# A change to a kernel

A Trainium2 kernel in raw Bass. Each change is traced through the code before it is run; then its result is given, and at the end why.

## The inputs

From the reference program:

~~~python
D_MODEL = 1024
BATCH = 1
SEQ = 256
DEPTH = 2
N_EVEN = (DEPTH + 1) // 2
N_ODD = DEPTH // 2
NORM_EPS = 1e-6
SSD_HEAD_DIM = 64
SSD_HEADS = 16
SSD_GROUPS = 2
SSD_HEADS_PER_GROUP = SSD_HEADS // SSD_GROUPS
SSD_STATE = 128
SSD_CHUNK = 128
CONV_WIDTH = 4
D_SSM = SSD_HEADS * SSD_HEAD_DIM
CONV_DIM = D_SSM + 2 * SSD_GROUPS * SSD_STATE
GLA_HEADS = 4
GLA_KEY_DIM = D_MODEL // 2
GLA_VAL_DIM = D_MODEL
GLA_HEAD_K = GLA_KEY_DIM // GLA_HEADS
GLA_HEAD_V = GLA_VAL_DIM // GLA_HEADS
GLA_GATE_RANK = 16
GLA_GATE_NORM = 16.0
GLA_CHUNK = 64
IN_SIZES = (D_SSM, CONV_DIM, SSD_HEADS, GLA_KEY_DIM, GLA_KEY_DIM, GLA_VAL_DIM, GLA_VAL_DIM, GLA_GATE_RANK)
IN_COLS = sum(IN_SIZES)
MIX_WIDTH = D_SSM + GLA_VAL_DIM
MLA_HEADS = 16
MLA_NOPE = 64
MLA_ROPE = 32
MLA_V = 64
MLA_Q_RANK = 384
MLA_KV_RANK = 256
ROPE_THETA = 10000.0
ATTN_BLOCK = 128
FFN_HIDDEN = -(-(8 * D_MODEL) // (3 * 256)) * 256
N_RET_HEADS = 4
RET_HEAD_DIM = 128
RET_WIDTH = N_RET_HEADS * RET_HEAD_DIM
def setup_inputs(seed=0):
    out = dict(first_inputs(seed))
    for name, value in second_inputs(seed + 1).items():
        if name != "x":
            out[name + "_2"] = value
    return out
def setup_inputs(seed=0):
    import zlib
    import numpy as np
    out = dict(_drawn_inputs(seed))
    spreads = {}
    factors = {'ssd_norm': 3.811,
     'gla_gk_b': 2.731,
     'gla_norm': 6.016,
     'mix_norm_odd': 8.0,
     'q_lora_norm': 8.0,
     'kv_lora_norm': 8.0,
     'q_nope_norm': 8.0,
     'q_rope_norm': 8.0,
     'k_nope_norm': 8.0,
     'k_rope_norm': 8.0,
     'ffn_norm': 2.72,
     'ret_norm_g_2': 31.237,
     'pool_scale_2': 22.693,
     'conv_b_pw1_2': 31.591,
     'conv_b_dw_2': 46.308,
     'conv_ln_g_2': 108.736,
     'conv_ln_b_2': 200.0,
     'conv_b_pw2_2': 200.0,
     'mixer_norm_g_2': 2.877,
     'ffn_norm_g_2': 8.0}
    for name, (base, spread) in spreads.items():
        noise = np.random.default_rng([zlib.crc32(name.encode()), seed]).standard_normal(out[name].shape)
        drawn = base * np.exp(spread * noise) if base else spread * noise
        out[name] = jnp.asarray(drawn.astype(out[name].dtype))
    for name, factor in factors.items():
        out[name] = (out[name] * factor).astype(out[name].dtype)
    return out
~~~

## The kernel

This version passes the check below. Parts that the changes do not touch are left out, as marked.

~~~python
from contextlib import ExitStack
import numpy as np
import concourse.bass as bass
from concourse import mybir
F32 = mybir.dt.float32
F32R = mybir.dt.float32r
I32 = mybir.dt.int32
U32 = mybir.dt.uint32
ALU = mybir.AluOpType
ACT = mybir.ActivationFunctionType
AX = mybir.AxisListType.X
P = 128
# ... lines 13 to 64 left out
def chunk_numbers():
    seen, out = {}, {}
    for n, part in enumerate(PLAN):
        i = seen.get(part[0], 0)
# ... lines 69 to 83 left out
class Tally:
# ... lines 85 to 91 left out
    def sig(self, key, *names, by=1):
        n = self.count.get(key, 0) + by
# ... lines 94 to 98 left out
    def at(self, name):
        return self.value.get(name, (None, 0))
# ... lines 101 to 108 left out
class Ring:
    def __init__(self, spots):
        self.over = tuple(range(8))
        self.turn = 0
        self.tenant = {}
        self.kept = set()
        self.spots = spots
    def take(self, name, bank=None, keep=False):
        if bank is None:
            while self.over[self.turn % len(self.over)] in self.kept:
                self.turn += 1
            bank = self.over[self.turn % len(self.over)]
            self.turn += 1
        gone = self.tenant.get(bank)
        self.tenant[bank] = name + ".gone"
        self.spots[name] = bank
        if keep:
            self.kept.add(bank)
        return bank, gone
class Room:
    def __init__(self, arena):
        self.arena, self.at = arena, 0
    def __call__(self, n, *shape):
        a = self.arena[:, self.at:self.at + n]
        self.at += n
        assert self.at <= self.arena.shape[1], self.at
        return cut(a, *shape) if shape else a
def cut(ap, a, b=None):
    if b is None:
        return ap.rearrange("p (a b) -> p a b", a=a)
    return ap.rearrange("p (a b c) -> p a b c", a=a, b=b)
def bc(ap, shape, axis):
    return ap.unsqueeze(axis).to_broadcast(shape)
def f32(ap):
    return ap.bitcast(F32)
class SsdTiles:
    def __init__(self, arena):
        room = Room(arena)
        self.xbc = room(12 * 259, 12)
        self.xs = room(2048, 2)
        self.bt = room(256, 2)
        self.zs, self.gs, self.v = room(2048, 2), room(2048, 2), room(2048, 2)
        self.q, self.k, self.X, self.U = (room(1024) for _ in range(4))
        self.kend = room(1024, 2)
        self.S = room(1536, 2, 3)
        self.sT = room(1024)
        self.xdte = room(1024)
        self.M = room(1536, 3)
        self.pv = room(1024, 2)
        self.cb4 = room(128)
        self.glT = room(256)
        small = room(32 * 14)
        self.w2 = room(512)
        a = 12 * 259 + 2304 + 2048
        self.acc = cut(arena[:, a:a + 3072], 12)
        self.xdt = cut(arena[:, 0:2048], 2)
        (self.dtr, self.nabs, self.u, self.w1, self.lw, self.dm, self.e0, self.dt, self.a, self.ea, self.acol,
         self.eac, self.dec) = [small[:, 32 * i:32 * i + 32] for i in range(13)]
class FfnTiles:
    def __init__(self, arena):
        self.gr, self.ur = arena[:, 0:512], arena[:, 512:1024]
        self.sg = cut(arena[:, 1024:2048], 2)
        self.hh = cut(arena[:, 2048:3072], 2)
        self.dg, self.rb = arena[:, 3072:3328], arena[:, 3328:3584]
        self.rb2 = bc(self.rb, [P, 2, 256], 1)
class MlaTiles:
    def __init__(self, arena):
        room = Room(arena)
        self.c1 = room(NC1)
        self.cq = room(1344, 2)
        self.qt = room(3072, 2, 16)
        self.kf = room(3072, 2, 16)
        self.v = room(2048, 2)
        self.o = room(2048, 2)
        self.qT = room(4096, 16)
        self.kT = room(4096, 16)
        self.Sb = [room(512) for _ in range(3)]
        self.PT = [room(512) for _ in range(2)]
        self.sqb = [room(512) for _ in range(2)]
        self.stats = room(32 * 4)
        self.kr = room(64, 2)
        self.tabs = [room(32, 2) for _ in range(8)]
        self.maskadd = self.c1[:, 0:256]
        self.cos, self.sin = cut(self.c1[:, 256:288], 2), cut(self.c1[:, 288:320], 2)
        self.cosq, self.sinq = room(64, 2), room(64, 2)
        a = 320 + 1344 + 6144
        self.swap = arena[:, a:a + 1024].rearrange("p (t h e) -> p t h e", t=2, h=16)
class RetTiles:
    def __init__(self, arena):
        room = Room(arena)
        self.c2 = room(NC2)
        room(2048)
        self.q, self.k, self.v, self.g, self.u, self.tq, self.tk = (room(1024, 2) for _ in range(7))
        self.qT, self.kT = room(1024, 4), room(1024, 4)
        self.Ms = room(1024, 2)
        self.kd, self.sta = room(512), room(512)
        self.tmp = room(512)
        self.pw = room(512)
        self.yT = room(1024, 4)
        self.cs, self.sn = room(128, 2), room(128, 2)
        self.ang, self.kk = room(128), room(128)
        self.ps = room(4)
        self.bst = room(48)
        self.mv = room(16)
        self.pi = self.ps[:, 0:2].bitcast(I32)
    def cst(self, name):
        a, n = C2[name]
        return self.c2[:, a:a + n]
ON_PE = (7, 8, 8, 8, 8, 9, 13, 18)
ON_POOL = (7, 8, 7, 8, 7, 8, 7, 3)
ON_DVE = tuple(30 - a - b for a, b in zip(ON_PE, ON_POOL))
FIRST = (10, 7, 7, 7, 7, 7, 6, 15)
DIAG0 = tuple(sum(ON_PE[:i]) for i in range(8))
NX = 12
AHEAD = 1
class ConfTiles:
    def __init__(self, arena):
        room = Room(arena)
        self.rows = room(1024)
        self.up = room(8 * 286, 8)
        self.cv = room(2048, 8)
        self.dn = room(2048, 2)
        self.sg = room(512, 2)
        self.bst = room(24)
        self.mv = room(4)
        self.part = room(256 * 3, 3)
        self.prod = room(256 * NX, NX)
        self.diag = room(2048 * len(DIAG_LOADS), 16 * len(DIAG_LOADS))
SSD_UNITS = [(c, g, hh) for c in range(2) for g in range(2) for hh in range(2)]
MLA_BLOCKS = [("q", 0, 16, 32, 64), ("q", 0, 8, 64, 0), ("q", 8, 8, 64, 0), ("k", 0, 8, 64, 0), ("k", 8, 8, 64, 0),
              ("v", 0, 8, 64, 0), ("v", 8, 8, 64, 0)]
MLA_ROUNDS = [x for h in range(0, 16, 4) for x in ((0, h, 4), (1, h, 2), (1, h + 2, 2))]
KV_SLOTS = (8, 9, 10, 11, 0)
def build(nc, d_x, d_ws, d_cols, d_c0, d_c1, d_c2, d_gkw2, d_poolw, d_rows, d_pos, d_diag, d_out):
    ctx = ExitStack()
    with ctx:
        def sb(name, shape, dt=F32):
            return ctx.enter_context(nc.sbuf_tensor(name, shape, dt))
        raw = sb("raw", [P, NR, CH])
        whi = sb("whi", [P, NH, CH], F32R)
        wlo = sb("wlo", [P, NH, CH], F32R)
        both = sb("both", [P, SLOTS, 512], F32R)
        ahi, alo = both[:, :, 0:256], both[:, :, 256:512]
        xt = sb("xt", [P, 2, 1024])
        cols = sb("cols", [P, NCOL])
        c0 = sb("c0", [P, NC0])
        st = sb("st", [P, 256])
        arena_at = nc.sbuf_base
        arena = sb("arena", [P, 24700])
        ahead = nc.alloc_sbuf_tensor_at("ahead", [P, 13312], F32R, offset=arena_at + 4 * 7808)
        early, a = {}, 0
        for n in EARLY:
            w = PLAN[n][2] * PLAN[n][4]
            early[n] = [ahead[:, a + i * w:a + i * w + w] for i in range(2)]
            a += 2 * w
        banks = [ctx.enter_context(nc.psum_tensor(f"pb{i}", [P, 512], F32)) for i in range(8)]
        keys = [f"{e}.{s}" for e in ("pe", "act", "dve", "pool") for s in STAGES]
        keys += ["act.hi", "dve.lo"] + [f"sp.raw{i}" for i in range(NR)] + [f"sp.{n}" for n in LOADS] + ["sp.out"]
        tally = Tally({k: ctx.enter_context(nc.semaphore("s_" + k.replace(".", "_"))) for k in keys})
        sig, at, last = tally.sig, tally.at, tally.last
        spots = {}
        ssd, ffn, mla, ret, conf = (T(arena) for T in (SsdTiles, FfnTiles, MlaTiles, RetTiles, ConfTiles))
        final_g = arena[:, 6144:7168]
        final_x = cut(arena[:, 4096:6144], 2)
        ones = c0[:, C0["ones"][0]:C0["ones"][0] + 128]
        ident = c0[:, 0:128]
        UM = c0[:, C0["U"][0]:C0["U"][0] + 128]
        gmask = c0[:, C0["gmask"][0]:C0["gmask"][0] + 128].bitcast(U32)
        reset = c0[:, C0["reset"][0]:C0["reset"][0] + 256]
        mhalf = st[:, 128:129]
# ... lines 279 to 286 left out
        def bank(name):
            return banks[spots.get(name, 0)]
# ... lines 289 to 341 left out
        def pe_program(e):
# ... lines 343 to 664 left out
            def mla_stage():
# ... lines 666 to 674 left out
                def project(bi):
                    kind, h0, nh, d, o0 = MLA_BLOCKS[bi]
                    kk, base = (3, 0) if kind == "q" else (2, 3)
                    n = CHUNK["w_uq", bi] if kind == "q" else CHUNK["w_ukv", (bi - 3) // 2]
                    wh, wl = weights(n)
                    cc = 512 if bi in (4, 6) else 0
                    for t in range(2):
                        b = claim(f"pj{bi}.{t}")
                        for k in range(kk):
                            if bi in (0, 3) and t == 0:
# ... lines 685 to 688 left out
                        fin = t == 1 and (kind == "q" or bi in (4, 6))
                        m.then_inc(*sig(key, f"pjm{bi}.{t}", *([f"done{n}"] if fin else [])))
                def turn_heads(hp):
                    for name, src in (("q", T.qt), ("k", T.kf)):
                        b = claim(f"{name}t{hp}")
                        e.wait_ge(*at("heads.rope" if name == "q" else "k.rope"))
                        e.wait_ge(*at(f"heads{hp // 4}"))
# ... lines 696 to 734 left out
                for bi in range(1, 6):
                    project(bi)
# ... lines 737 to 760 left out
            def ret_stage():
# ... lines 762 to 789 left out
                def values():
                    for t in range(2):
                        b = claim(f"bi{t}", keep=True)
# ... lines 793 to 922 left out
        def act_program(e):
# ... lines 924 to 932 left out
            def own():
                e.wait_ge(*last("act"))
# ... lines 935 to 1142 left out
            def mla_stage():
# ... lines 1144 to 1168 left out
                def values(bi):
                    for t in range(2):
                        e.wait_ge(*at(f"pjm{bi}.{t}"))
                        run(key, f"pj{bi}.{t}.gone", T.v[:, t, 512 * bi - 2560:512 * bi - 2048], bank(f"pj{bi}.{t}")[:, :],
                            ACT.Copy, scale=st[:, 10 + t:11 + t])
                    tally.value[f"mla.v{bi - 5}"] = at(f"pj{bi}.1.gone")
                for bi in range(5):
                    for t in range(2):
                        i = 2 * bi + t
                        e.wait_ge(*at(f"pjm{bi}.{t}"))
                        if i == 0:
                            own()
                        if bi in (0, 3):
                            e.wait_ge(*at("mla.rkv" if bi else "mla.rq"))
                        if i >= 2:
                            e.wait_ge(*at(f"red{i - 2}"))
                        a = (8 if bi < 3 else 10) + t
                        run(key, f"hsq{i}", T.sqb[t], bank(f"pj{bi}.{t}")[:, :], ACT.Square, scale=st[:, a:a + 1])
                        if i:
                            root(key, i - 1)
                    if bi == 0:
# ... lines 1190 to 1193 left out
                def turn_heads(hp):
                    e.wait_ge(*at(f"qT{hp}"))
                    run(key, f"qh{hp}", T.qT[0:96, 2 * hp:2 * hp + 2, :], cut(bank(f"qt{hp}")[0:96, :], 2), ACT.Copy,
                        scale=col("qfull", 0, 1, 96))
                    tally.value[f"qt{hp}.gone"] = at(f"qh{hp}")
# ... lines 1199 to 1235 left out
            def root(key, i):
                bi, (kind, h0, nh, d, o0) = i // 2, MLA_BLOCKS[i // 2]
# ... lines 1238 to 1363 left out
        def dve_program(e):
            def own():
                e.wait_ge(*last("dve"))
# ... lines 1367 to 1374 left out
            def tt(key, names, out, a, b, op):
                e.tensor_tensor(out, a, b, op).then_inc(*sig(key, *names))
# ... lines 1377 to 1387 left out
            def sum_squares(key, s, t):
                e.wait_ge(*at(f"sq{s}.{t}1"))
                tt(key, [f"ss{s}.{t}"], st[:, 4 + t:5 + t], st[:, 2 * t:2 * t + 1], st[:, 2 * t + 1:2 * t + 2], ALU.add)
# ... lines 1391 to 1406 left out
            def residual(key, s, t, part=range(2)):
                for c in part:
                    e.wait_ge(*at(f"sum{s}.{t}{c}"))
                    v = xt[:, t, half(c)]
                    tt(key, [f"x{s + 1}.{t}{c}"], v, v, bank(f"out{s}.{t}{c}")[:, :], ALU.add)
# ... lines 1412 to 1423 left out
            def ssd_stage():
# ... lines 1425 to 1441 left out
                def conv(j):
                    for w in range(3):
                        for ft in (2 * j, 2 * j + 1):
                            e.wait_ge(*at(f"cvd{ft}" if w else f"acc{ft}"))
                            stt(key, ["conv", f"cvd{ft}"], T.acc[:, ft, :], T.xbc[:, ft, w:w + 256],
                                col("conv_w", 12 * w + ft), T.acc[:, ft, :], ALU.mult, ALU.add)
# ... lines 1448 to 1457 left out
                def masked(n):
# ... lines 1459 to 1471 left out
                    tt(key, [f"masked{n}"], cut(m, 4), cut(m, 4), bc(T.cb4, [P, 4, 128], 1), ALU.mult)
                def add_y(c, g):
                    gsl = half(g)
                    if c == 1:
# ... lines 1476 to 1478 left out
                        tt(key, [f"off{g}.gone"], cut(tmp, 8), cut(bank(f"off{g}")[:, :], 8),
                           bc(T.eac[:, 16 + 8 * g:24 + 8 * g], [P, 8, 64], 2), ALU.mult)
                        own()
                        tt(key, [], T.xs[:, 1, gsl], T.xs[:, 1, gsl], tmp, ALU.add)
                    e.wait_ge(*at(f"y{4 * c + 2 * g + 1}"))
                    own()
                    tt(key, [f"Y{c}{g}", f"Y{c}{g}.gone"], T.xs[:, c, gsl], T.xs[:, c, gsl], bank(f"Y{c}{g}")[:, :],
                       ALU.add)
                def states(h):
# ... lines 1488 to 1494 left out
                    stt(key, [f"stB{h}.gone"], s_[:, 1, :], s_[:, 0, :], T.dec[:, 4 * h + 1:4 * h + 2],
                        bank(f"stB{h}")[:, 0:256], ALU.mult, ALU.add)
                    own()
                    stt(key, [f"S{h}", f"stA{h}.gone"], s_[:, 2, :], s_[:, 1, :], T.dec[:, 4 * h + 2:4 * h + 3],
                        bank(f"stA{h}")[:, 256:512], ALU.mult, ALU.add)
# ... lines 1500 to 1507 left out
                for j in range(6):
                    lo(3 + j)
                    conv(j)
                    if j == 0:
                        e.wait_ge(*at("glT"))
                        for t in range(2):
                            tt(key, ["glT.gone"], T.dtr[:, 16 * t:16 * t + 16], bank("glT")[:, 32 * t + 16:32 * t + 32],
                               col("dt_bias", 0, 16), ALU.add)
                        own()
                        stt(key, ["nabs"], T.nabs, T.dtr, -1.0, T.dtr, ALU.mult, ALU.min)
                    if j == 1:
                        e.wait_ge(*at("u"))
                        ts(key, ["w1"], T.w1, T.u, 1.0, ALU.add)
# ... lines 1521 to 1525 left out
                        tt(key, [], T.dm, T.dm, T.e0, ALU.add)
                        own()
                        recip(key, [], T.dm)
                    if j == 2:
                        e.wait_ge(*at("lw"))
                        own()
                        tt(key, [], T.lw, T.lw, T.e0, ALU.add)
# ... lines 1533 to 1537 left out
                        stt(key, [], T.dt, T.dtr, 0.0, T.lw, ALU.max, ALU.add)
                        e.wait_ge(*at("ea"))
                        own()
                        stt(key, ["a"], cut(T.a, 2), cut(T.dt, 2), -1.0, bc(T.ea[:, 0:16], [P, 2, 16], 1), ALU.mult,
# ... lines 1542 to 1545 left out
                    if j == 4:
# ... lines 1547 to 1551 left out
                        ts(key, ["U2"], T.U, T.U, 1.0, ALU.add)
# ... lines 1553 to 1556 left out
                for i in range(4):
                    lo(9 + i)
                    if i == 0:
                        own()
                        for h in range(4):
                            hs = slice(256 * h, 256 * h + 256)
                            e.tensor_tensor_scan(T.X[:, hs], reset, T.U[:, hs], 0.0, ALU.mult, ALU.add).then_inc(
# ... lines 1564 to 1566 left out
                for t in range(2):
                    e.wait_ge(*at(f"xs{t}1.gone"))
                    tt(key, ["xdt"], cut(T.xdt[:, t, :], 16), cut(T.xs[:, t, :], 16),
                       bc(T.dt[:, 16 * t:16 * t + 16], [P, 16, 64], 2), ALU.mult)
                    own()
                    tt(key, [], cut(T.xs[:, t, :], 16), cut(T.xs[:, t, :], 16),
                       bc(col("d_skip", 0, 16), [P, 16, 64], 2), ALU.mult)
# ... lines 1574 to 1644 left out
                        i = 8 + 2 * c + g
                        ts(key, ["ys"], T.zs[:, c, half(g)], T.zs[:, c, half(g)], st[:, i:i + 1], ALU.mult)
                for j in range(7):
                    lo(CHUNK["w_out", 0] + j + 2)
                    if j < 6:
                        turn(j + 2)
            def ffn_stage(f):
                s, key = 2 * f + 1, f"dve.ffn{f}"
                def add_halves(name, out):
                    for i in range(2):
                        v = out[:, 256 * i:256 * i + 256]
                        e.wait_ge(*at(f"{name}.{i}.fix"))
                        tt(key, [f"{name}.{i}.gone"], v, v, bank(f"{name}.{i}")[:, 0:256], ALU.add)
                opening(key, s, "ffn_norm" if f < 2 else "ffn_norm_g", 8 * (f % 2), CHUNK[f"up{f}", 0])
                for j in range(12):
                    if j < 11:
                        if j > 1:
                            lo(CHUNK[f"gate{f}", j] + 2)
                        add_halves(f"f{f}.g{j}", ffn.gr)
                        if j == 0:
                            e.wait_ge(*at(f"r{s}"))
                            for t in range(2):
                                ts(key, [f"f{f}.dg"], ffn.dg[:, 128 * t:128 * t + 128], ident, st[:, 4 + t:5 + t], ALU.mult)
                            lo(CHUNK[f"gate{f}", 0] + 2)
                            e.wait_ge(*at(f"f{f}.rb.gone"))
                        own()
                        tt(key, [f"f{f}.g{j}"], cut(ffn.gr, 2), cut(ffn.gr, 2), ffn.rb2, ALU.mult)
                        lo(CHUNK[f"up{f}", j] + 2)
                        add_halves(f"f{f}.u{j}", ffn.ur)
                        own()
                        tt(key, [], cut(ffn.ur, 2), cut(ffn.ur, 2), ffn.rb2, ALU.mult)
                        e.wait_ge(*at(f"f{f}.s{j}"))
                        if j >= 2:
                            e.wait_ge(*at(f"f{f}.hhi{j - 2}.1"))
                        own()
                        tt(key, [f"f{f}.h{j}"], ffn.hh[:, j % 2, :], ffn.sg[:, j % 2, :], ffn.ur, ALU.mult)
                        if j < 10:
                            lo(CHUNK[f"down{f}", j - 1] + 2 if j else CHUNK[f"gate{f}", 1] + 2)
                        for i in range(2):
                            slot = 8 + (2 * j + i) % 4
                            e.wait_ge(*at(f"f{f}.hhi{j}.{i}"))
                            tt(key, [f"f{f}.hlo{j}.{i}"], alo[:, slot, :], ffn.hh[:, j % 2, 256 * i:256 * i + 256],
                               f32(ahi[:, slot, :]), ALU.subtract)
                        for n in EARLY:
                            if EARLY[n] == CHUNK[f"up{f}", j] + 3:
                                lo(n)
                    if j == 10:
                        lo(CHUNK[f"down{f}", 9] + 2)
                if f > 1:
                    lo(CHUNK[f"down{f}", 10] + 2)
                    residual(key, s, 0)
                    if f == 3:
                        sum_squares(key, 8, 0)
                    residual(key, s, 1)
            def mla_stage():
                key, T = "dve.mla", mla
                n0 = CHUNK["w_dqkv", 0]
                opening(key, 2, "mix_norm_odd", 0, n0 + 1)
                e.wait_ge(*at("in.c1"))
                for i, (tab, a) in enumerate(((T.cos, 0), (T.sin, 16), (T.cos, 16), (T.sin, 0))):
                    tt(key, ["tabs"], T.tabs[4 + i], tab, bc(col("k_rope_norm", a, 16), [P, 2, 16], 1), ALU.mult)
                tt(key, [], T.cosq[:, :, 0:16], T.cos, bc(col("q_rope_norm", 0, 16), [P, 2, 16], 1), ALU.mult)
                tt(key, [], T.cosq[:, :, 16:32], T.cos, bc(col("q_rope_norm", 16, 16), [P, 2, 16], 1), ALU.mult)
                stt(key, [], T.sinq[:, :, 0:16], T.sin, -1.0, bc(col("q_rope_norm", 16, 16), [P, 2, 16], 1), ALU.mult, ALU.mult)
                tt(key, [], T.sinq[:, :, 16:32], T.sin, bc(col("q_rope_norm", 0, 16), [P, 2, 16], 1), ALU.mult)
                lo(n0 + 2)
                lo(CHUNK["w_ukv", 1])
                fill(key, "cqT.0", [8, 9], ["cqhi0", "cqhi1"], ["cqlo0", "cqlo1"], [col("q_lora", 0), col("q_lora", 1)])
                fill(key, "cqT.1", [10], ["cqhi2"], ["cqlo2"], [col("q_lora", 2)])
                lo(CHUNK["w_o", 0])
                e.wait_ge(*at("mla.rk"))
                for t in range(2):
                    ts(key, [f"kr{t}"], T.kr[:, t, :], T.cq[:, t, 640:672], st[:, 12 + t:13 + t], ALU.mult)
                def scales(i):
                    a = 16 * i if i < 2 else 32 + 8 * (i - 2)
                    return T.stats[:, a:a + MLA_BLOCKS[i // 2][2]]
                def turn_up(i):
                    e.wait_ge(*at(f"root{i}"))
                    recip(key, [], scales(i))
                def finish(i):
# ... lines 1725 to 1744 stand in the diff
                        if i >= 2:
                            turn_up(i - 2)
                        e.wait_ge(*at(f"hsq{i}"))
                        e.tensor_reduce(scales(i), cut(T.sqb[t], MLA_BLOCKS[bi][2]), AX, ALU.add).then_inc(
                            *sig(key, f"red{i}"))
                        if i >= 2:
                            finish(i - 2)
# ... lines 1752 to 1759 stand in the diff
                def turn_heads(hp):
                    e.wait_ge(*at(f"kT{hp}"))
                    ts(key, [f"kh{hp}", f"kt{hp}.gone"], T.kT[0:96, 2 * hp:2 * hp + 2, :], cut(bank(f"kt{hp}")[0:96, :], 2),
                       col("kfull", 0, 1, 96), ALU.mult, sc, ALU.mult)
                def attend(i):
                    t, h0, nh = MLA_ROUNDS[i]
                    nk = 128 * (t + 1)
                    S = T.Sb[i % 3]
                    m = mx[:, 16 * t + h0:16 * t + h0 + nh]
                    e.wait_ge(*at(f"Sm{i}"))
                    if i >= 3:
                        e.wait_ge(*at(f"PT{i - 3}"))
                    tt(key, [f"S{i}.gone"], cut(S, nh), cut(bank(f"S{i}")[:, :], nh),
                       bc(T.maskadd[:, 256 - nk:256], [P, nh, nk], 1), ALU.add)
                    own()
                    e.tensor_reduce(m, cut(S, nh), AX, ALU.max, negate=True).then_inc(*sig(key, f"m{i}"))
                def turn_p(i):
                    if i % 2:
                        e.wait_ge(*at(f"PT{i}"))
                        if i >= 2:
                            e.wait_ge(*at(f"mixm{i - 2}"))
                        copy(key, [f"cp{i}", f"P{i}.gone"], T.PT[1], bank(f"P{i}")[:, :])
                def mix(i):
                    t, h0, nh = MLA_ROUNDS[i]
                    g = h0 // 8
                    if (h0 + nh) % 8 == 0:
                        c = 16 * t + 8 * g
                        e.wait_ge(*at(f"mixm{i}"))
                        recip(key, [], sums[:, c:c + 8])
                        own()
                        tt(key, [f"mix{t}{g}.gone", f"att{g}.{t}"], cut(T.o[:, t, half(g)], 8),
                           cut(bank(f"mix{t}{g}")[:, :], 8), bc(sums[:, c:c + 8], [P, 8, 64], 2), ALU.mult)
                turn_heads(0)
                turn_heads(1)
                for i in range(15):
                    if i < 12:
                        attend(i)
                    if i % 3 < 2 and i < 9:
                        turn_heads(2 + 2 * (i // 3) + i % 3)
                    if i in (2, 5):
                        lo(CHUNK["w_o", 1 + i // 3])
                    if 2 <= i < 14:
                        turn_p(i - 2)
                    if i >= 3:
                        mix(i - 3)
                def turn(j):
                    s0 = 8 + (2 * j) % 4
                    fill(key, f"at{j}.0", [s0, s0 + 1], [f"ahi{j}.0", f"ahi{j}.1"], [f"alo{j}.0", f"alo{j}.1"],
                         [None, None])
                turn(0)
                for j in range(3):
                    turn(j + 1)
                    if j:
                        lo(CHUNK["w_o", j] + 2)
            def ret_stage():
                key, T = "dve.ret", ret
                opening(key, 4, "mixer_norm_g", 0, CHUNK["ret_w_in", 1])
                p1, p2 = 6.28125, 0.0019340515136718750
                p3 = 2 * np.pi - p1 - p2
                def angles(off, dst, name):
                    fl = dst.rearrange("p a b -> p (a b)")
                    own()
                    ts(key, [], T.kk, T.ang, 1 / (2 * np.pi), ALU.mult, off, ALU.add)
                    own()
                    ts(key, [], T.kk, T.kk, 12582912.0, ALU.add)
                    own()
                    ts(key, [], T.kk, T.kk, 12582912.0, ALU.subtract)
                    own()
                    stt(key, [], fl, T.kk, -p1, T.ang, ALU.mult, ALU.add)
                    own()
                    stt(key, [], fl, T.kk, -p2, fl, ALU.mult, ALU.add)
                    own()
                    stt(key, [], fl, T.kk, -p3, fl, ALU.mult, ALU.add)
                    own()
                    ts(key, [], fl, fl, off * 2 * np.pi, ALU.add)
                    own()
                    ts(key, [name], fl, fl, 3.1415925, ALU.min, -3.1415925, ALU.max)
                def rotate(src, rot, t, name):
                    s4, r4 = cut(src[:, t, :], 4), cut(rot[:, t, :], 4)
                    x1, x2 = s4[:, :, 0:64], s4[:, :, 64:128]
                    cb, sb_ = bc(T.cs[:, t, :], [P, 4, 64], 1), bc(T.sn[:, t, :], [P, 4, 64], 1)
# ... lines 1841 to 1850 left out
                    tt(key, [name], r4[:, :, 64:128], r4[:, :, 64:128], tmp4, ALU.add)
                for i in range(5):
# ... lines 1853 to 1870 left out
                    if i == 3:
                        own()
                        tt(key, ["kd"], cut(T.kd, 4), cut(T.tk[:, 0, :], 4), bc(T.cst("kdec"), [P, 4, 128], 2), ALU.mult)
# ... lines 1874 to 1900 left out
                tt(key, ["cross.gone"], cut(ro[:, 1, :], 4), cut(bank("cross")[:, :], 4),
                   bc(T.cst("qdec"), [P, 4, 128], 2), ALU.mult)
                e.wait_ge(*at("bim1"))
                own()
                tt(key, ["bi1.gone"], ro[:, 1, :], ro[:, 1, :], bank("bi1")[:, :], ALU.add)
# ... lines 1906 to 1925 left out
            def conf_stage():
# ... lines 1927 to 1934 left out
                def tap(ft, w, a=0, b=256):
# ... lines 1936 to 1938 left out
                    stt(key, [name] + ([f"acc{ft}.gone"] if end and b == 256 else []), T.cv[:, ft, a:b] if end else acc,
                        T.up[:, ft, w + a:w + b], col("w_dw", 8 * w + ft), acc, ALU.mult, ALU.add)
# ... lines 1941 to 1947 left out
                def gated(ft):
                    e.wait_ge(*at(f"sg{ft}"))
                    stt(key, [f"up{ft}", f"p1.{ft}.gone"], T.up[:, ft, 30:286], bank(f"p1.{ft}")[:, 0:256], col("b_pw1", ft),
                        T.sg[:, ft % 2, :], ALU.add, ALU.mult)
                def add_taps(ft, name, a=0, b=256):
                    e.wait_ge(*at(f"{name}.m"))
                    e.wait_ge(*at(f"dwt{ft}" + (f".{a // 128}" if ft == 7 else "")))
                    tt(key, [("dx" if ON_POOL[ft] and ft < 7 else "dw") + name[2:], f"{name}.gone"], T.cv[:, ft, a:b], T.cv[:, ft, a:b],
                       bank(name)[:, 0:b - a], ALU.add)
# ... lines 1957 to 2000 left out
                losses(0, range(0, 2))
                stats_of(1, 1)
                aggregate(1)
                losses(0, range(2, 4))
                normal(1, 0)
                losses(0, range(4, 8))
                normal(1, 1)
                losses(1, range(3))
                lo(CHUNK["pw2", 2])
                losses(1, range(3, 8))
                e.wait_ge(*at("in.rows"))
                for t in range(2):
                    tt(key, [], xt[:, t, :], xt[:, t, :], T.rows, ALU.add)
                lo(CHUNK["pw2", 3])
                lo(CHUNK["pw2", 3] + 1)
                own()
            ssd_stage()
            ffn_stage(0)
            mla_stage()
            ffn_stage(1)
            ret_stage()
            ffn_stage(2)
            conf_stage()
            ffn_stage(3)
            sum_squares("dve.end", 8, 1)
            e.wait_ge(*at("in.fg"))
            for t in range(2):
                e.wait_ge(*at(f"r8.{t}"))
                stt("dve.end", [f"end.{t}"], final_x[:, t, :], xt[:, t, :], st[:, 4 + t:5 + t], final_g, ALU.mult, ALU.mult)
        def pool_program(e):
            e.memset(mhalf, -0.5).then_inc(*sig("pool.ssd"))
            def own():
                e.wait_ge(*last("pool"))
            def tt(key, names, out, a, b, op):
                e.tensor_tensor(out, a, b, op).then_inc(*sig(key, *names))
            def power(key, name, ap):
                own()
                tt(key, [name], ap, ap, mhalf.to_broadcast([P, ap.shape[1]]), ALU.pow)
            def rstd(key, name, ap, n):
                e.tensor_scalar(ap, ap, 1.0 / n, EPS, ALU.mult, ALU.add).then_inc(*sig(key))
                power(key, name, ap)
            def rstd_x(key, s):
                for t in range(2):
                    e.wait_ge(*at(f"ss{s}.{t}"))
                    rstd(key, f"r{s}.{t}", st[:, 4 + t:5 + t], 1024)
            def rope(key, x1, x2, tab, ra, rb, name):
                cg1, sg2, cg2, sg1 = tab
                tt(key, [], ra, x2, sg2, ALU.mult)
                tt(key, [], rb, x1, sg1, ALU.mult)
                own()
                tt(key, [], x1, x1, cg1, ALU.mult)
                tt(key, [], x2, x2, cg2, ALU.mult)
                own()
                tt(key, [], x1, x1, ra, ALU.subtract)
                tt(key, [name], x2, x2, rb, ALU.add)
            def ssd_stage():
                key, T = "pool.ssd", ssd
                rstd_x(key, 0)
                e.wait_ge(*at("hi0"))
                tt(key, ["lo0"], wlo[:, 0, 0:256], raw[:, 0, 0:256], f32(whi[:, 0, 0:256]), ALU.subtract)
                e.wait_ge(*at("hi1"))
                tt(key, ["lo1.b"], wlo[:, 1, 1024:2048], raw[:, 1, 1024:2048], f32(whi[:, 1, 1024:2048]), ALU.subtract)
                e.memset(T.xbc[:, :, 0:3], 0.0).then_inc(*sig(key, "zpad"))
                e.memset(T.sT[:, :], 0.0).then_inc(*sig(key, "zsT"))
                for h in range(4):
                    e.wait_ge(*at(f"osq{h}"))
                    rstd(key, f"rh{h}", st[:, 12 + 2 * h:14 + 2 * h], 256)
                e.wait_ge(*at("zsq"))
                rstd(key, "rz", st[:, 8:12], 512)
            def mla_stage():
                key, T = "pool.mla", mla
                rstd_x(key, 2)
                e.wait_ge(*at("qsq"))
                rstd(key, "mla.rq", st[:, 8:10], 384)
                e.wait_ge(*at("ksq"))
                rstd(key, "mla.rkv", st[:, 10:12], 256)
                rstd(key, "mla.rk", st[:, 12:14], 32)
                e.wait_ge(*at("kr1"))
                rope(key, T.kr[:, :, 0:16], T.kr[:, :, 16:32], T.tabs[4:8], cut(T.PT[0][:, 0:32], 2),
                     cut(T.PT[1][:, 0:32], 2), "kr.rope")
# ... lines 2081 to 2086 stand in the diff
                rstd(f"pool.ffn{f}", f"r{s}", st[:, 4:6], 1024)
            ssd_stage()
            rstd_both(0)
            mla_stage()
            rstd_both(1)
            rstd_x("pool.ret", 4)
            for t in range(2):
                vv = cut(ret.mv[:, 8 * t:8 * t + 8], 4)[:, :, 1]
                e.wait_ge(*at(f"mv{t}"))
                e.tensor_scalar(vv, vv, EPS, None, ALU.add).then_inc(*sig("pool.ret"))
                power("pool.ret", f"rr{t}", vv)
            rstd_both(2)
            rstd_x("pool.conf", 6)
            made = 0
            def join(ft, name, a, b):
                e.wait_ge(*at(f"dx{name}"))
                tt("pool.conf", [f"dw{name}", f"part.gone{ft}"], conf.cv[:, ft, a:b], conf.cv[:, ft, a:b],
                   conf.part[:, ft % 3, a:b], ALU.add)
            for ft in range(8):
                acc = conf.part[:, ft % 3, :]
                for i in range(1, ON_POOL[ft]):
                    if i == 1:
                        e.wait_ge(*at(f"part{ft}"))
                    else:
                        own()
                    e.wait_ge(*at(f"prod{made}"))
                    tt("pool.conf", [f"summed{made}", f"sum{ft}"], acc, acc, conf.prod[:, made % NX, :], ALU.add)
                    made += 1
                if ft and ft < 7 and ON_POOL[ft - 1]:
                    own()
                    join(ft - 1, f"{ft - 1}", 0, 256)
            for t in range(2):
                own()
                join(6, f"6.{t}", 128 * t, 128 * t + 128)
                vv = conf.mv[:, 2 * t + 1:2 * t + 2]
                e.wait_ge(*at(f"cmv{t}"))
                e.tensor_scalar(vv, vv, EPS, None, ALU.add).then_inc(*sig("pool.conf"))
                power("pool.conf", f"cr{t}", vv)
            rstd_both(3)
            rstd_x("pool.end", 8)
        for program in (sp_program, pe_program, act_program, dve_program, pool_program):
            program(Dry())
        tally.again()
        block = ctx.enter_context(nc.Block())
        block.sync(sp_program)
        block.tensor(pe_program)
        block.vector(dve_program)
        block.scalar(act_program)
        block.gpsimd(pool_program)
def shape_constants():
    i = np.arange(P)
    c0 = np.zeros((P, NC0), np.float32)
    c0[:, 0:128] = np.eye(P)
    c0[:, 128:256] = i[:, None] <= i[None, :]
    c0[:, 256:384] = (i[:, None] <= i[None, :]) & (i[:, None] // 64 == i[None, :] // 64)
    c0[:, 384:640] = (np.arange(256) % 64 != 0)[None, :]
    c0[:, 640:768] = 1.0
    c0[:, 768] = EPS
    c1 = np.zeros((P, NC1), np.float32)
    c1[:, 128:256] = np.where(i[None, :] <= i[:, None], 0.0, -1e30)
    inv = (1.0 / (np.float32(10000.0) ** (np.arange(0, 32, 2, dtype=np.float32) / np.float32(32)))).astype(np.float32)
    ang = (np.arange(256, dtype=np.float32)[:, None] * inv[None, :]).astype(np.float32).astype(np.float64)
    c1[:, 256:288] = np.cos(ang).reshape(2, P, 16).transpose(1, 0, 2).reshape(P, 32)
    c1[:, 288:320] = np.sin(ang).reshape(2, P, 16).transpose(1, 0, 2).reshape(P, 32)
    c2 = np.zeros((P, NC2), np.float32)
    lg = np.log1p(-(2.0 ** (-5.0 - np.arange(4))))
    rel = i[None, :] - i[:, None]
    for h in range(4):
        c2[:, 128 * h:128 * h + 128] = np.where(rel >= 0, np.exp(lg[h] * np.maximum(rel, 0)), 0.0) * 128.0 ** -0.5
        c2[:, 512 + h] = np.exp(lg[h] * (127.0 - i)) * 128.0 ** -0.5
        c2[:, 516 + h] = np.exp(lg[h] * (i + 1.0))
    f = np.arange(64, dtype=np.float32)
    c2[:, 520:584] = (np.float32(10000.0) ** (-f / np.float32(64)))[None, :]
    t = np.arange(256)
    for gi, w in enumerate((2, 4, 8, 16)):
        s = t[:, None]
        band = ((s <= t[None, :]) & (s > t[None, :] - w)) / np.minimum(t + 1, w)[None, :] - (s == t[None, :])
        c2[:, 584 + 384 * gi:584 + 384 * gi + 256] = band[0:128]
        c2[:, 584 + 384 * gi + 256:584 + 384 * gi + 384] = band[128:256, 128:256]
    return c0, c1, c2
# ... lines 2167 to 2210 left out
    for name, key in (("qfull", "q_nope_norm"), ("kfull", "k_nope_norm")):
# ... lines 2212 to 2246 left out
~~~

## The check

Each version is built for the chip and then run in the instruction-level simulator with its race detector on. The run must end, and the outputs must be finite and agree with the reference within bounds. A version can fail by a data race, a semaphore race, a deadlock, NaN or inf, wrong values, a read of memory that it has not written, or a refusal by the build. The simulator fills memory that was never written with NaN and refuses most reads of bytes that still belong to an earlier tile. The race detector takes semaphore waits and drains, with what follows from them, as order. Queue order serves between TensorE's matmuls and transposes, except in the row-tile case below; on another engine it does not order a compute instruction's write after an earlier compute instruction's read, whatever the distance. It also counts as data races, when nothing orders them, two engines on one PSUM bank and 32-partition quadrant, reads included; two matmuls from different row tiles of one tiling mode into one bank and quadrant; and two Pool instructions in which different Q7 cores both read or both write the same 16 partitions, the cores being counted from each operand's start partition. A wait on an engine's compute instruction covers its earlier compute instructions. Most reads of SBUF or PSUM bytes last written under another tensor's name are refused, padding included.

## Change 1, to the kernel above

~~~diff
--- before.py
+++ after.py
@@ -1725,20 +1725,11 @@
                     bi, t = i // 2, i % 2
                     kind, h0, nh, d, o0 = MLA_BLOCKS[bi]
                     dst = (T.qt if kind == "q" else T.kf)[:, t, h0:h0 + nh, o0:o0 + d]
-                    names = {1: ["qrope"], 7: ["heads0"], 9: ["heads1"]}.get(i, [])
+                    names = {0: ["qrope0"], 1: ["qrope1"], 7: ["heads0"], 9: ["heads1"]}.get(i, [])
                     a = (8 if kind == "q" else 10) + t
                     own()
                     stt(key, [f"pj{bi}.{t}.gone"] + names, dst, cut(bank(f"pj{bi}.{t}")[:, :], nh), st[:, a:a + 1],
                         bc(scales(i), [P, nh, d], 2), ALU.mult, ALU.mult)
-                def rope():
-                    x = T.qt[:, :, :, 64:96]
-                    own()
-                    tt(key, [], T.swap[:, :, :, 0:16], x[:, :, :, 16:32], bc(T.sinq[:, :, 0:16], [P, 2, 16, 16], 2), ALU.mult)
-                    tt(key, [], T.swap[:, :, :, 16:32], x[:, :, :, 0:16], bc(T.sinq[:, :, 16:32], [P, 2, 16, 16], 2), ALU.mult)
-                    own()
-                    tt(key, [], x, x, bc(T.cosq, [P, 2, 16, 32], 2), ALU.mult)
-                    own()
-                    tt(key, ["heads.rope"], x, x, T.swap, ALU.add)
                 for bi in range(5):
                     for t in range(2):
                         i = 2 * bi + t
@@ -1752,8 +1743,6 @@
                     if bi == 0:
                         fill(key, "kvT.0", [11, 0], ["kvhi0", "kvhi1"], ["kvlo0", "kvlo1"],
                              [col("kv_lora", 0), col("kv_lora", 1)])
-                    if bi == 1:
-                        rope()
                 for i in (8, 9):
                     turn_up(i)
                     finish(i)
@@ -2081,6 +2070,15 @@
                 own()
                 for t in range(2):
                     e.tensor_copy(T.kf[:, t, :, 64:96], bc(T.kr[:, t, :], [P, 16, 32], 1)).then_inc(*sig(key, "k.rope"))
+                for t in range(2):
+                    x, y = T.qt[:, t, :, 64:96], T.swap[:, t]
+                    e.wait_ge(*at(f"qrope{t}"))
+                    tt(key, [], y[:, :, 0:16], x[:, :, 16:32], bc(T.sinq[:, t, 0:16], [P, 16, 16], 1), ALU.mult)
+                    tt(key, [], y[:, :, 16:32], x[:, :, 0:16], bc(T.sinq[:, t, 16:32], [P, 16, 16], 1), ALU.mult)
+                    own()
+                    tt(key, [], x, x, bc(T.cosq[:, t, :], [P, 16, 32], 1), ALU.mult)
+                    own()
+                    tt(key, ["heads.rope"], x, x, y, ALU.add)
             def rstd_both(f):
                 s = 2 * f + 1
                 e.wait_ge(*at(f"ss{s}.1"))
~~~

### Trace

1. The diff, in order.
 - DVE `finish(i)`: name `qrope` at i=1 becomes `qrope0` at i=0 and `qrope1` at i=1, on `dve.mla`.
 - DVE `rope()` is removed. It touched `T.qt[:, :, :, 64:96]`, `T.swap`, `T.sinq`, `T.cosq` and name `heads.rope`.
 - The call `rope()` at `bi == 1` is removed.
 - Pool `mla_stage` gains, after the `k.rope` copies, a loop over t doing the same arithmetic per token tile on `pool.mla`. It waits on `qrope{t}` and signals `heads.rope`. No PSUM bank is touched.

2. The renamed signal. Is any waiter left on the old `qrope`? The printed code has none. Its purpose on ACT, if any, would lie in left-out lines, so nothing is concluded from it. For t=0, `finish(0)` runs in DVE trip i=2, after `hsq2`; for t=1, `finish(1)` runs in trip i=3. Block 0 is `("q", 0, 16, 32, 64)`, so `finish(0)` and `finish(1)` write `T.qt[:, t, 0:16, 64:96]`, exactly what Pool reads. Each Pool wait therefore covers its writer.

3. Shapes and legality. `T.qt` is [P, 2, 16, 96]; x is [P, 16, 32] and y = `T.swap[:, t]` is [P, 16, 32]. `T.sinq[:, t, 0:16]` is [P, 16], broadcast to [P, 16, 16]. `T.cosq[:, t, :]` is [P, 32], broadcast to [P, 16, 32]. All of it is fp32 SBUF. The Trainium skill bars GpSimd from PSUM, and multiply and add already run on Pool in `rope(key, ...)`. This is legal.

4. Are `cosq` and `sinq` complete before Pool reads them? DVE writes them right after `tabs`, before the loop. A wait on `qrope0` covers earlier DVE instructions, so they are complete.

5. Hazards inside the Pool loop. For t=0, two products write the two halves of y from x; then `own()`, x times cos; then `own()`, x plus y. The read of x precedes its overwrite with a wait between, and the write of y precedes its read with a wait between. The first products of t=1 touch other x and y columns. All operands start at partition 0, so each Q7 core stays with its own 16 partitions. No Pool-side hazard remains.

6. Does DVE collide with Pool on `T.qt`? `finish(2)` to `finish(5)` write `o0=0, d=64`, columns 0:64 of each head. Pool uses 64:96. The bytes are disjoint.

7. The readers of the rotated q. PE `turn_heads` does `e.wait_ge(*at("heads.rope" if name == "q" else "k.rope"))`. With two signals under one name, the Dry pass leaves the value of the later signal (t=1), and the PE program is emitted from that table before Pool's second pass. A wait on t=1 covers t=0. The order is good. No cycle is seen either: Pool waits on DVE trips 2 and 3, which do not wait on `heads.rope` in printed lines.

8. The removed block had an implicit effect: `T.swap` was written and read by DVE in program order before `red4`. Which bytes is it? `a = 320 + 1344 + 6144` = 7808, so swap is arena 7808:8832. The layout with c1 of 320 gives cq 320:1664, qt 1664:4736, kf 4736:7808 and v 7808:9856. So `T.v[:, 0, :]` is 7808:8832, the very same columns as swap. Swap t=0 is 7808:8320 and swap t=1 is 8320:8832.

9. Who writes v? ACT `values(bi)` writes `T.v[:, t, 512 * bi - 2560:512 * bi - 2048]`. For bi=5, t=0 this is 7808:8320, all of swap t=0. For bi=6, t=0 it is 8320:8832, all of swap t=1. The only wait inside is `e.wait_ge(*at(f"pjm{bi}.{t}"))`.

10. How was that closed before? ACT trip i=9 waits `red7`, and `red7` follows `rope()` on DVE's queue. A wait on a DVE instruction covers earlier ones, so v could not be written until swap was done with. Now `red7` covers `finish(1)` and the signal `qrope1`, but not the Pool work that follows the signal.

11. Is there another edge from Pool's last add to `values(5)`? Candidates:
 - `pjm5.0` comes from PE. The PE list reads `for bi in range(1, 6): project(bi)`, and `heads.rope` is waited on only in `turn_heads`. Printed `project` lines wait on weights and a claimed bank, neither tied to rope.
 - ACT's `mla.rq` and `mla.rkv` waits are on Pool, but those signals come earlier in Pool's queue than the rope.
 - `red8` and `red9` are DVE, and DVE waits on no Pool result after `mla.rk`.
 None orders it.

12. One path could close it: ACT `turn_heads(0)` waits `qT0`, which PE produces after waiting `heads.rope`. If ACT called `turn_heads(0)` before `values(5)`, v would be safe. The call order is in left-out lines. PE issues project(5) straight after project(4) in its printed loop, which makes an ACT evacuation of pj5 ahead of the head transposes the natural order. For `values(6)` such an edge may well exist, but `values(5)` is the exposed one.

13. Does swap also meet weights in `ahead`, which starts at the same column 7808? Pool's first swap write follows `finish(0)`, which follows `hsq2` and so `pjm1.0`. Project(0) has then finished with its weights. Which chunk lies first in `ahead` is set in left-out lines. If it is block 0, as the plan order suggests, the write is safe; project(1) at t=1 may still be running, on another chunk.

14. Timing of the suspected pair. Pool has 8 tensor operations. By the Trainium skill on GPSIMD, two-input elementwise work costs about 2.6 cycles per element there, so the 512-element operations take over 1 µs each. ACT meanwhile passes trips 4 to 9 and reaches `values(5)` unblocked by Pool. A detector working from order needs no actual overlap: Pool's write and read of 7808:8320 and ACT's write there have no chain between them.

15. Weighing. Shapes, names, the q readers and Pool's own hazards all close. The scratch alias with `T.v` lost the order that came from DVE's queue. It fails as an unordered ACT write against Pool accesses, which the detector reports ahead of any wrong value. The doubt is the unseen ACT call order. The forecast is a data race on arena columns 7808:8320.

Verdict before the run: it fails with a data race (chance of passing: 21 in 100).

### Result

The version failed with a data race.

~~~text
RaceCondition: Single-core race (core 0)
WRITE(arena) without proper synchronization with prior op READ(arena) which is Pool instruction #48, but this WRITE is only synchronized with Pool instructions through #36.
Prior Instruction I-13045 :  PL TensorTensor wait:S[s_pool_mla]>=21 out=[dt.float32@arena_set+1728:[[24700, 128], [96, 16], [1, 32]]] in=[dt.float32@arena_set+1728:[[24700, 128], [96, 16], [1, 32]], dt.float32@arena_set+7808:[[24700, 128], [1, 512]]] op=AluOpType.add  update:S[s_pool_mla]++1
Current Instruction I-11565 : ACT Activation wait:S[s_pe_mla]>=21 out=[dt.float32@arena_set+7808:[[24700, 128], [1, 512]]] in=[dt.float32@pb5_set:[[512, 128], [1, 512]], 0, dt.float32@st_set+10:[[256, 128], [1, 1]], 0] func=ActivationFunctionType.Copy  update:S[s_act_mla]++1
~~~

## Trying a fix

Steps 9 to 11 hold: Pool instruction #48 is the t=0 add reading `T.swap[:, 0]` at 7808, and the ACT write is `values(5)`, t=0, ordered only through Pool #36. ACT must wait for `heads.rope` before writing `T.v`; this also covers `values(6)` over swap t=1.

~~~diff
--- before.py
+++ after.py
@@ -1168,4 +1168,5 @@
                         accum_out=st[:, 12 + t:13 + t])
                 def values(bi):
+                    e.wait_ge(*at("heads.rope"))
                     for t in range(2):
                         e.wait_ge(*at(f"pjm{bi}.{t}"))
~~~

`heads.rope` resolves to the t=1 add, so every Pool access to swap precedes both value blocks. Pool needs only `finish(0)` and `finish(1)`, which need `hsq2` and `hsq3`; ACT likely issues those before `values(5)`, so no cycle is expected. The remaining risk is a fault hidden by the first: swap t=0 now written earlier over the `ahead` weights, where project(0) has finished but the chunk order is unseen. Chance of passing: 88 in 100.

The patched version passed the check.

The run confirms that ordering ACT's `T.v` writes after `heads.rope` removes the race without a deadlock; the patched version was not run on a chip. The patch cures the fault and keeps the rotation on Pool. It orders slightly more than the bytes need: `values(5)` at t=0 writes only the swap t=0 columns but waits for the t=1 add, and at t=1 it writes 8832:9344, outside swap, after the same wait. Separate names per t would allow narrower waits. "Pool needs only `finish(0)` and `finish(1)`" is false: Pool's queue also waits on `qsq`, `ksq` and `kr1`. The forecast of no cycle rested on ACT's call order, which stands in left-out lines and was guessed; the run found no deadlock.

## Why change 1 failed

The deciding rule comes from the message: a write needs order after another engine's earlier read of the same bytes. The Trainium skill's architecture page says engines synchronize only through semaphores. Before the change, `rope()` ran on DVE ahead of `red4`, and ACT's wait on `red7` covered it.

A chip could therefore be harmed: v could overwrite scratch before the add, or Pool's products could overwrite v (not run).

The trace in hindsight. The trace's forecast was right. Steps 8 to 11 decided it: the shared columns, the lost `red7` order, and no other edge.

Step 14 holds in saying ACT reaches `values(5)` "unblocked by Pool". At bi=3 ACT does wait `mla.rkv`, a Pool signal, but it comes before `mla.rk` in Pool's queue. DVE waits `mla.rk` before its loop, so the `red` waits of ACT's earlier trips already cover it.

Step 12 rested on ACT's left-out call order. The message settles it: no earlier wait of ACT's covers that add. Step 13 guessed at the chunk order in `ahead`; the message does not settle that, but the patched version leaves the swap columns in place and its run reported no clash there.

The possible clash of swap t=1 with `values(6)`, left open in step 12, is likewise not settled by the message. In the patched version the wait in `values(bi)` orders that write too.

To carry over. When work moves to another engine, check which buffers alias its scratch, and whether the other uses of those bytes, before and after, were ordered against it only through the old engine's queue.
